# A change to a kernel

A Trainium2 kernel in Tile for eight cores. Each change is traced through the code before it is run; then its result is given, and at the end why.

## The inputs

From the reference program:

~~~python
D_MODEL = 1024
BATCH = 1
SEQ = 2048
DEPTH = 1
D_SSM = D_MODEL
SSM_HEAD_DIM = 64
SSM_HEADS = D_SSM // SSM_HEAD_DIM
SSM_GROUPS = 2
SSM_STATE = 128
CONV_WIDTH = 5
CHUNK = 128
D_XBC = D_SSM + 2 * SSM_GROUPS * SSM_STATE
ATTN_HEAD_DIM = 64
ATTN_HEADS = D_MODEL // ATTN_HEAD_DIM
ATTN_KV_HEADS = 4
D_ATTN = ATTN_HEADS * ATTN_HEAD_DIM
D_KV = ATTN_KV_HEADS * ATTN_HEAD_DIM
WINDOW = 128
BLOCK = 128
D_MIX = D_SSM + D_ATTN
D_FF = 4 * D_MODEL
EPS = 1e-6
IN_SIZES = (D_SSM, D_XBC, 2 * SSM_HEADS, D_ATTN, D_KV, D_KV)
D_IN = sum(IN_SIZES)
IN_OFFSETS = tuple(int(o) for o in np.cumsum(IN_SIZES)[:-1])
kernel_name = "hybrid_ssd_swa_encoder_layer"
_drawn_inputs = setup_float32
def setup_float32(seed: int = 0) -> dict:
    key = jax.random.key(0)
    ks = jax.random.split(key, 18)
    f32 = jnp.float32
    nrm = lambda k, shape, scale: jax.random.normal(k, shape, f32) * scale
    gain = lambda k, shape: 1.0 + 0.05 * jax.random.normal(k, shape, f32)
    dt0 = jnp.exp(jax.random.uniform(ks[5], (DEPTH, 2, SSM_HEADS), f32,
                                     jnp.log(1e-3), jnp.log(1e-1)))
    dt_bias = dt0 + jnp.log(-jnp.expm1(-dt0))
    a_log = jnp.log(jax.random.uniform(ks[6], (DEPTH, 2, SSM_HEADS), f32, 1.0, 16.0))
    return {
        "x": nrm(ks[0], (BATCH, SEQ, D_MODEL), 1.0),
        "norm_mix_pre": gain(ks[1], (DEPTH, D_MODEL)),
        "w_in": nrm(ks[2], (DEPTH, D_MODEL, D_IN), D_MODEL ** -0.5),
        "conv_w": nrm(ks[3], (DEPTH, CONV_WIDTH, D_XBC), CONV_WIDTH ** -0.5),
        "conv_b": nrm(ks[4], (DEPTH, D_XBC), 0.01),
        "dt_bias": dt_bias,
        "a_log": a_log,
        "d_skip": gain(ks[7], (DEPTH, SSM_HEADS)),
        "ssm_norm": gain(ks[8], (DEPTH, D_SSM)),
        "attn_sink": nrm(ks[9], (DEPTH, ATTN_HEADS), 0.5),
        "w_out": nrm(ks[10], (DEPTH, D_MIX, D_MODEL), D_MIX ** -0.5),
        "norm_mix_post": gain(ks[11], (DEPTH, D_MODEL)),
        "norm_mlp_pre": gain(ks[12], (DEPTH, D_MODEL)),
        "w_up": nrm(ks[13], (DEPTH, D_MODEL, D_FF), D_MODEL ** -0.5),
        "w_down": nrm(ks[14], (DEPTH, D_FF, D_MODEL), D_FF ** -0.5),
        "norm_mlp_post": gain(ks[15], (DEPTH, D_MODEL)),
    }
def setup_float32(seed=0):
    import zlib
    import numpy as np
    out = dict(_drawn_inputs(seed))
    spreads = {}
    factors = {'conv_b': 4.877, 'd_skip': 3.48, 'attn_sink': 8.0}
    for name, (base, spread) in spreads.items():
        noise = np.random.default_rng([zlib.crc32(name.encode()), seed]).standard_normal(out[name].shape)
        drawn = base * np.exp(spread * noise) if base else spread * noise
        out[name] = __import__('jax').numpy.asarray(drawn.astype(out[name].dtype))
    for name, factor in factors.items():
        out[name] = (out[name] * factor).astype(out[name].dtype)
    return out
def setup_inputs():
    return {k: jnp.asarray(v).astype(jnp.bfloat16) for k, v in setup_float32(0).items()}
~~~

## The kernel

This version passes the check below.

~~~python
import numpy as np
import ml_dtypes
import concourse.bass as bass
import concourse.tile as tile
from concourse import mybir
from concourse.libnrt import PhysicalAddress, get_dma_mask_from_physical, logical_to_physical_core_id
AF = mybir.ActivationFunctionType
OP = mybir.AluOpType
BF = mybir.dt.bfloat16
FH = mybir.dt.float16
F32 = mybir.dt.float32
EPS = 1e-6
D = 1024
NH = 16
def input_shard_spec():
    return {}
def _consts():
    i = np.arange(128)
    le = (i[:, None] <= i[None, :]).astype(np.float64)
    ge = (i[:, None] >= i[None, :]).astype(np.float64)
    lt = (i[:, None] < i[None, :]).astype(np.float64)
    gt = (i[:, None] > i[None, :]).astype(np.float64)
    cb = np.eye(128).astype(ml_dtypes.bfloat16)
    ch = np.concatenate([gt, lt, le, ge, np.ones((128, 128))], 1).astype(np.float16)
    q = i[:, None]
    k = np.arange(384)[None, :]
    dist = np.abs(k - 128 - q)
    pc = np.zeros((8, 128, 2, 384), np.float32)
    fl = np.ones((8, 128, 20), np.float32)
    for r in range(8):
        for c in range(2):
            key = (2 * r + c) * 128 + k - 128
            ok = (dist <= 128) & (key >= 0) & (key < 2048)
            pc[r, :, c] = np.where(ok, -dist, -(2.0 ** 30))
    for h in range(NH):
        slope = 2.0 ** (-8.0 * (h + 1) / NH)
        fl[:, (h % 2) * 64:(h % 2) * 64 + 64, 4 + h // 2] = 0.125 / slope
    fl[:, :, 12:] = -0.5
    fl[0, :, 0] = 0.0
    fl[7, :, 3] = 0.0
    return cb, ch, pc.astype(ml_dtypes.bfloat16), fl
def kernel(tc, ins, outs):
    nc = tc.nc
    V, S, G, T = nc.vector, nc.scalar, nc.gpsimd, nc.tensor
    cbn, chn, pcn, fln = _consts()
    cb_d = nc.inline_tensor(cbn, "c_bf")
    ch_d = nc.inline_tensor(chn, "c_fh")
    pc_d = nc.inline_tensor(pcn, "c_dist")
    fl_d = nc.inline_tensor(fln, "c_flag")
    from contextlib import ExitStack
    st = ExitStack()
    wp = st.enter_context(tc.tile_pool(name="w", bufs=6))
    cp = st.enter_context(tc.tile_pool(name="const", bufs=1))
    ps = st.enter_context(tc.psum_pool(name="ps", bufs=8))
    NB = {"pj": 2, "s": 2, "pt": 2, "sd": 2}
    def psum(tag, shape, dt=F32, name="ps"):
        return ps.tile(shape, dt, name=name, tag=tag, bufs=NB[tag])
    def flat(ap):
        return ap.rearrange("p a b -> p (a b)")
    p_small = st.enter_context(tc.tile_pool(name="small", bufs=4))
    p1c = ExitStack()
    p1 = p1c.enter_context(tc.tile_pool(name="p1", bufs=1))
    p1r = p1c.enter_context(tc.tile_pool(name="p1r", bufs=2))
    wi, wo, wu, wd = ins["w_in"][0], ins["w_out"][0], ins["w_up"][0], ins["w_down"][0]
    def w_load(src, n, name):
        k = src.shape[0] // 128
        t = wp.tile([128, k, n], BF, name=name, tag="w")
        nc.sync.dma_start(out=t[:], in_=src.rearrange("(c p) n -> p c n", p=128))
        return t
    hT = p1.tile([128, 8, 512], BF, name="hT")
    pid = nc.sync.partition_id()
    x = ins["x"]
    def k2tile(shape, name, dt=BF):
        return p1.tile(shape, dt, name=name, tag="k2", bufs=9)
    xt = [k2tile([128, D], f"x{j}") for j in range(4)]
    offs = [(pid * 256 + 1920) % 2048, pid * 256, pid * 256 + 128, (pid * 256 + 256) % 2048]
    vec = cp.tile([84, 128], BF, name="vec")
    nc.scalar.dma_start(out=vec[0:8, :], in_=ins["norm_mix_pre"][0].rearrange("(c p) -> c p", p=128))
    cb = cp.tile([128, 128], BF, name="cb")
    nc.scalar.dma_start(out=cb[:], in_=cb_d[:, :])
    nc.scalar.dma_start(out=vec[8:68, :], in_=ins["conv_w"][0].rearrange("t (c p) -> (t c) p", p=128))
    for j in (1, 2):
        nc.sync.dma_start(out=xt[j][:], in_=x[0, bass.ds(offs[j], 128), :])
    flag = cp.tile([128, 20], F32, name="flag")
    nc.sync.dma_start(out=flag[:], in_=fl_d[bass.ds(pid, 1)].rearrange("a p n -> p (a n)"))
    w_q = [w_load(wi[:, 2592:3104], 512, "w_q0")]
    for j in (0, 3):
        nc.sync.dma_start(out=xt[j][:], in_=x[0, bass.ds(offs[j], 128), :])
    w_dt = cp.tile([128, 8, 32], BF, name="w_dt")
    nc.sync.dma_start(out=w_dt[:], in_=wi[:, 2560:2592].rearrange("(c p) n -> p c n", p=128))
    w_bc = w_load(wi[:, 2048:2560], 512, "w_bc")
    ident = cb[:, 0:128]
    nhalf = flag[:, 12:20]
    nc.scalar.dma_start(out=vec[68:76, :], in_=ins["ssm_norm"][0].rearrange("(c p) -> c p", p=128))
    nc.scalar.dma_start(out=vec[76:84, :], in_=ins["norm_mlp_pre"][0].rearrange("(c p) -> c p", p=128))
    def bc_load(name, ap, n, dt=BF):
        t = cp.tile([128, n], dt, name=name)
        nc.sync.dma_start(out=t[:], in_=ap.partition_broadcast(128))
        return t
    dtb = bc_load("dtb", ins["dt_bias"][0].rearrange("a h -> (a h)"), 32)
    alg = bc_load("alg", ins["a_log"][0].rearrange("a h -> (a h)"), 32)
    ch = cp.tile([128, 640], FH, name="ch")
    nc.sync.dma_start(out=ch[:], in_=ch_d[:, :])
    gt_h, lt_h, le_h, ge_h, ones_h = (ch[:, 128 * i:128 * i + 128] for i in range(5))
    cbr = cp.tile([12, 128], BF, name="cbr")
    nc.sync.dma_start(out=cbr[:], in_=ins["conv_b"][0].rearrange("(c p) -> c p", p=128))
    dskb = cp.tile([128, 8], BF, name="dskb")
    for a in range(2):
        nc.sync.dma_start(out=dskb[64 * a:64 * a + 64, :], in_=ins["d_skip"][0].rearrange("(c a) -> a c", a=2)[a].partition_broadcast(64))
    w_q.append(w_load(wi[:, 3104:3616], 512, "w_q1"))
    w_kv = w_load(wi[:, 3616:4128], 512, "w_kv")
    dist = cp.tile([128, 2, 384], BF, name="dist")
    nc.sync.dma_start(out=dist[:], in_=pc_d[bass.ds(pid, 1)].rearrange("a p c n -> p (a c) n"))
    snk = bc_load("snk", ins["attn_sink"][0], NH)
    w_xs = [w_load(wi[:, 1024 + 512 * i:1536 + 512 * i], 512, f"w_xs{i}") for i in range(2)]
    w_z = [w_load(wi[:, 512 * i:512 * i + 512], 512, f"w_z{i}") for i in range(2)]
    w_o = [w_load(wo[512 * i:512 * i + 512, :], D, f"w_o{i}") for i in (2, 3, 0, 1)]
    vps = psum("sd", [128, 84], BF, "vps")
    T.transpose(vps[:], vec[:], ident[0:84, 0:84])
    vecT = cp.tile([128, 84], F32, name="vecT")
    V.tensor_copy(vecT[:], vps[:])
    nmix, nssm, nmlp = vecT[:, 0:8], vecT[:, 68:76], vecT[:, 76:84]
    cwh = cp.tile([128, 60], F32, name="cwh")
    V.tensor_scalar(cwh[:], vecT[:, 8:68], 0.5, None, op0=OP.mult)
    def rstd_of(ss, name, scale=1.0 / D, eps=EPS, n=1):
        v = p_small.tile([128, n], F32, name=name + "v", tag="rs_v")
        V.tensor_scalar(v[:], ss, scale, eps, op0=OP.mult, op1=OP.add)
        r = p_small.tile([128, n], F32, name=name + "r", tag="rs_r")
        G.tensor_tensor(r[:], v[:], nhalf[:, 0:n], op=OP.pow)
        return r
    hts = [k2tile([128, D], f"h{j}") for j in range(4)]
    for pair in ((1, 2), (0, 3)):
        for j in pair:
            ss = p_small.tile([128, 1], F32, name=f"ss{j}", tag="ss")
            junk = p1r.tile([128, D], BF, name=f"junk{j}", tag="r2", bufs=3)
            if j in (1, 0):
                S.activation(junk[:], xt[j][:], AF.Square, accum_out=ss[:])
            else:
                V.scalar_tensor_tensor(junk[:], xt[j][:], 1.0, xt[j][:], op0=OP.mult, op1=OP.mult, accum_out=ss[:])
            r = rstd_of(ss[:], f"rx{j}")
            if j in (0, 3):
                V.tensor_scalar(hts[j][:], xt[j][:], r[:], flag[:, j:j + 1], op0=OP.mult, op1=OP.mult)
            else:
                V.tensor_scalar(hts[j][:], xt[j][:], r[:], None, op0=OP.mult)
        for cc_ in range(2):
            tp_ = psum("s" if cc_ else "pt", [128, 4, 2, 128], BF, f"hps{pair[0]}{cc_}")
            for c4 in range(4):
                c = 4 * cc_ + c4
                for n, j in enumerate(pair):
                    T.transpose(tp_[:, c4, n, :], hts[j][:, 128 * c:128 * c + 128], ident)
                if pair[0] == 1:
                    dst, src = hT[:, c, 128:384], flat(tp_[:, c4])
                else:
                    dst, src = hT[:, c, :].rearrange("p (a b) -> p a b", b=128)[:, 0::3, :], tp_[:, c4]
                if c % 2 == 0:
                    V.tensor_scalar(dst, src, nmix[:, c:c + 1], None, op0=OP.mult)
                else:
                    S.activation(dst, src, AF.Copy, scale=nmix[:, c:c + 1])
    dps = psum("sd", [128, 2, 32], F32, "dps")
    for t in range(2):
        for c in range(8):
            T.matmul(dps[:, t, :], hT[:, c, 128 + 128 * t:256 + 128 * t], w_dt[:, c, :], start=c == 0, stop=c == 7)
    qT = p1.tile([128, 8, 256], BF, name="qT")
    def q_proj(i):
        pp = psum("pj", [128, 256], F32, f"qps{i}")
        for c in range(8):
            T.matmul(pp[:], w_q[i // 4][:, c, 128 * (i % 4):128 * (i % 4) + 128], hT[:, c, 128:384], start=c == 0, stop=c == 7)
        S.activation(qT[:, i, :], pp[:], AF.Copy, scale=flag[:, 4 + i:5 + i])
    for i in range(4):
        q_proj(i)
    u = p1.tile([128, 2, 32], F32, name="u")
    V.tensor_tensor(u[:], dps[:], dtb[:].unsqueeze(1).to_broadcast([128, 2, 32]), op=OP.add)
    au = p1.tile([128, 2, 32], F32, name="au")
    S.activation(au[:], u[:], AF.Abs)
    S.activation(au[:], au[:], AF.Exp, scale=-1.0)
    S.activation(au[:], au[:], AF.Ln, bias=1.0)
    dt = p1.tile([128, 2, 32], F32, name="dt")
    V.scalar_tensor_tensor(dt[:], u[:], 0.0, au[:], op0=OP.max, op1=OP.add)
    aexp = p1.tile([128, 32], F32, name="aexp")
    S.activation(aexp[:], alg[:], AF.Exp)
    dA0 = p1.tile([128, 2, 32], F32, name="dA0")
    V.scalar_tensor_tensor(dA0[:], dt[:], -1.0, aexp[:].unsqueeze(1).to_broadcast([128, 2, 32]), op0=OP.mult, op1=OP.mult)
    dA = p1.tile([128, 2, 32], FH, name="dA")
    V.tensor_scalar(dA[:], dA0[:], -60000.0, None, op0=OP.max)
    dAf = p1.tile([128, 2, 32], F32, name="dAf")
    V.tensor_copy(dAf[:], dA[:])
    nsnk = p1.tile([128, NH], F32, name="nsnk")
    V.tensor_scalar(nsnk[:], snk[:], -1.0, None, op0=OP.mult)
    dec = p1.tile([128, 2, 96], F32, name="dec")
    for c in range(2):
        eps_ = psum("sd", [128, 96], F32, f"eps{c}")
        T.matmul(eps_[:, 0:16], le_h, dA[:, c, 0:16], start=True, stop=True)
        T.matmul(eps_[:, 16:32], ge_h, dA[:, c, 16:32], start=True, stop=True)
        T.matmul(eps_[:, 32:48], gt_h, dA[:, c, 0:16], start=True, stop=True)
        T.matmul(eps_[:, 48:64], lt_h, dA[:, c, 16:32], start=True, stop=True)
        T.matmul(eps_[:, 64:96], ones_h, dA[:, c, :], start=True, stop=True)
        S.activation(dec[:, c, :], eps_[:], AF.Exp)
    wfb = p1.tile([128, 2, 32], F32, name="wfb")
    V.tensor_tensor(wfb[:], dec[:, :, 32:64], dt[:], op=OP.mult)
    mixT = cp.tile([128, 16, 256], BF, name="mixT")
    bcn = p1.tile([128, 4, 256], BF, name="bcn")
    xs = p1.tile([128, 8, 256], BF, name="xs")
    kT = p1.tile([128, 4, 512], BF, name="kT")
    vt = p1.tile([128, 4, 4, 65], BF, name="vt")
    def att_proj():
        for gp in range(2):
            pp = psum("pj", [128, 512], F32, f"kps{gp}")
            for c in range(8):
                T.matmul(pp[:], w_kv[:, c, 128 * gp:128 * gp + 128], hT[:, c, :], start=c == 0, stop=c == 7)
            V.tensor_copy(kT[0:64, 2 * gp, :], pp[0:64, :])
            V.tensor_copy(kT[64:128, 2 * gp + 1, :], pp[64:128, :])
            nc.scalar.dma_start(out=kT[64:128, 2 * gp, :], in_=kT[0:64, 2 * gp, :])
            nc.scalar.dma_start(out=kT[0:64, 2 * gp + 1, :], in_=kT[64:128, 2 * gp + 1, :])
        V.memset(vt[:, :, :, 64:65], 1.0)
        for j in range(4):
            pp = psum("pj", [128, 4, 64], F32, f"vps{j}")
            for c in range(8):
                T.matmul(flat(pp[:]), hT[:, c, 128 * j:128 * j + 128], w_kv[:, c, 256:512], start=c == 0, stop=c == 7)
            S.copy(vt[:, j, :, 0:64], pp[:])
        for i in range(4, 8):
            q_proj(i)
    class Att:
        def __init__(self, c, g):
            self.c, self.g = c, g
            self.sp = {}
        def score(self, j):
            c, g, h = self.c, self.g, 4 * self.g + j
            if j == 0:
                self.nm = p1r.tile([128, 4], F32, name=f"nm{c}{g}", tag="nm")
                self.P = p1r.tile([128, 4, 384], BF, name=f"P{c}{g}", tag="P", bufs=2)
            hs = slice(64 * (h % 2), 64 * (h % 2) + 64)
            self.sp[j] = psum("s", [128, 384], F32, f"sp{c}{h}")
            T.matmul(self.sp[j][:], qT[hs, h // 2, 128 * c:128 * c + 128], kT[hs, g, 128 * c:128 * c + 384], start=True, stop=True)
        def prob(self, j):
            c, g, h = self.c, self.g, 4 * self.g + j
            slope = 2.0 ** (-8.0 * (h + 1) / NH)
            sb = p1r.tile([128, 384], F32, name=f"sb{c}{h}", tag="sb", bufs=2)
            V.tensor_tensor_reduce(sb[:], self.sp[j][:], dist[:, c, :], -slope, nsnk[:, h:h + 1], OP.add, OP.min, self.nm[:, j:j + 1])
            S.activation(self.P[:, j, :], sb[:], AF.Exp, bias=self.nm[:, j:j + 1], scale=-1.0)
        def sink(self):
            c, g = self.c, self.g
            self.es = p1r.tile([128, 4], F32, name=f"es{c}{g}", tag="es")
            V.tensor_tensor(self.es[:], self.nm[:], snk[:, 4 * g:4 * g + 4], op=OP.add)
            S.activation(self.es[:], self.es[:], AF.Exp)
        def turn(self, jj, eng=None):
            c, g = self.c, self.g
            if jj == 0:
                self.PT = p1r.tile([128, 4, 3, 128], BF, name=f"PT{c}{g}", tag="PT", bufs=2)
            tp_ = psum("pt", [128, 2, 3, 128], BF, f"ptp{c}{g}{jj}")
            for j in range(2):
                for kb in range(3):
                    T.transpose(tp_[:, j, kb, :], self.P[:, 2 * jj + j, 128 * kb:128 * kb + 128], ident)
            o, i_ = self.PT[:, 2 * jj:2 * jj + 2].rearrange("p a b c -> p (a b c)"), tp_[:].rearrange("p a b c -> p (a b c)")
            if eng is None:
                eng = V if jj == 0 and g % 2 == 0 else S
            if eng is V:
                V.tensor_copy(o, i_)
            else:
                S.copy(o, i_)
        def av(self):
            c, g = self.c, self.g
            op_ = psum("pt", [128, 4, 65], F32, f"op{c}{g}")
            for j in range(4):
                for kb in range(3):
                    T.matmul(op_[:, j, :], self.PT[:, j, kb, :], vt[:, c + kb, g, :], start=kb == 0, stop=kb == 2)
            den = p1r.tile([128, 4], F32, name=f"den{c}{g}", tag="den")
            V.tensor_tensor(den[:], self.es[:], op_[:, :, 64], op=OP.add)
            V.reciprocal(den[:], den[:])
            self.ya = p1r.tile([128, 256], BF, name=f"ya{c}{g}", tag="ya")
            V.tensor_tensor(self.ya[:].rearrange("p (j d) -> p j d", j=4), op_[:, :, 0:64],
                            den[:].unsqueeze(2).to_broadcast([128, 4, 64]), op=OP.mult)
        def store(self):
            c, g = self.c, self.g
            yp = psum("pt", [128, 2, 128], BF, f"yap{c}{g}")
            for ct in range(2):
                T.transpose(yp[:, ct, :], self.ya[:, 128 * ct:128 * ct + 128], ident)
            S.copy(mixT[:, 8 + 2 * g:10 + 2 * g, 128 * c:128 * c + 128], yp[:])
    def attention(c, gs):
        for g in gs:
            at = Att(c, g)
            for j in range(4):
                at.score(j)
                at.prob(j)
            at.sink()
            at.turn(0)
            at.turn(1)
            at.av()
            at.store()
    diags = {}
    def diag_of(ct):
        dg = p1.tile([128, 5, 128], BF, name=f"diag{ct}", tag="diag", bufs=4)
        for tp in range(5):
            sc = cwh[:, tp * 12 + ct:tp * 12 + ct + 1]
            if tp == 4:
                S.activation(dg[:, tp, :], ident, AF.Copy, scale=sc)
            elif tp % 2 == 1:
                V.tensor_scalar(dg[:, tp, :], ident, sc, None, op0=OP.mult)
            else:
                G.tensor_scalar(dg[:, tp, :], ident, sc, 1.0, op0=OP.mult, op1=OP.mult)
        return dg
    def xbc(ct):
        if ct >= 8:
            w, o = w_bc, (ct - 8) * 128
        else:
            w, o = w_xs[ct // 4], (ct % 4) * 128
        dg = diag_of(ct)
        pp = psum("pj", [128, 260], F32, f"xbc{ct}")
        for c in range(8):
            T.matmul(pp[:], w[:, c, o:o + 128], hT[:, c, 126:386], start=c == 0, stop=c == 7)
        xb = p1r.tile([128, 260], BF, name=f"xb{ct}", tag="xb", bufs=3)
        if ct % 2 == 0:
            V.tensor_copy(xb[:], pp[:])
        else:
            S.copy(xb[:], pp[:])
        cps = psum("sd", [128, 256], F32, f"cps{ct}")
        for tp in range(5):
            T.matmul(cps[:], dg[:, tp, :], xb[:, tp:tp + 256], start=tp == 0, stop=False)
        T.matmul(cps[:], cbr[:], ident[0:12, ct:ct + 1].to_broadcast([12, 256]), start=False, stop=True)
        th = p1r.tile([128, 256], BF, name=f"th{ct}", tag="th", bufs=2)
        S.activation(th[:], cps[:], AF.Tanh)
        dst = bcn[:, ct - 8, :] if ct >= 8 else xs[:, ct, :]
        V.scalar_tensor_tensor(dst, th[:], 1.0, cps[:], op0=OP.add, op1=OP.mult)
    L = p1.tile([128, 2, 16, 128], BF, name="L")
    def decay_mats(c):
        for h0 in range(0, 16, 4):
            rf = p1r.tile([128, 4, 128], FH, name=f"rf{c}{h0}", tag="rf", bufs=2)
            rb = p1r.tile([128, 4, 128], FH, name=f"rb{c}{h0}", tag="rb", bufs=2)
            for j in range(4):
                sf, sb_ = dAf[:, c, h0 + j:h0 + j + 1], dAf[:, c, 16 + h0 + j:17 + h0 + j]
                V.tensor_scalar(rf[:, j, :], le_h, sf, None, op0=OP.mult)
                if j == 0:
                    V.tensor_scalar(rb[:, j, :], ge_h, sb_, None, op0=OP.mult)
                else:
                    G.tensor_scalar(rb[:, j, :], ge_h, sb_, 1.0, op0=OP.mult, op1=OP.mult)
            ep = psum("pt", [128, 4, 128], F32, f"ep{c}{h0}")
            T.matmul(flat(ep[:]), gt_h, flat(rf[:]), start=True, stop=False)
            T.matmul(flat(ep[:]), lt_h, flat(rb[:]), start=False, stop=True)
            S.activation(L[:, c, h0:h0 + 4, :], ep[:], AF.Exp)
    V.tensor_scalar(cbr[:], cbr[:], 0.5, None, op0=OP.mult)
    dskf = p1.tile([128, 8], F32, name="dskf")
    V.tensor_copy(dskf[:], dskb[:])
    snd = p1.tile([128, 8, 264], BF, name="snd", tag="snd")
    s0 = p1.tile([128, 2, 1024], BF, name="s0")
    sndv = snd[:, :, 0:256].rearrange("p r (d f) -> p r d f", d=2)
    CBm, Bt = [], []
    for ct in (8, 9, 10, 11):
        xbc(ct)
    att_proj()
    decay_mats(0)
    for c in range(2):
        sl = slice(128 * c, 128 * c + 128)
        btp = psum("sd", [128, 256], BF, f"btp{c}")
        for g in range(2):
            T.transpose(btp[:, 128 * g:128 * g + 128], bcn[:, g, sl], ident)
        bt = p1.tile([128, 256], BF, name=f"bt{c}")
        V.tensor_copy(bt[:], btp[:])
        Bt.append(bt)
        cbp = psum("sd", [128, 2, 128], F32, f"cbp{c}")
        for g in range(2):
            T.matmul(cbp[:, g, :], bcn[:, g, sl], bcn[:, 2 + g, sl], start=True, stop=True)
        cbm = p1.tile([128, 2, 2, 128], BF, name=f"cbm{c}")
        V.tensor_tensor(cbm[:, 0], cbp[:], le_h.unsqueeze(1).to_broadcast([128, 2, 128]), op=OP.mult)
        V.tensor_tensor(cbm[:, 1], cbp[:], ge_h.unsqueeze(1).to_broadcast([128, 2, 128]), op=OP.mult)
        CBm.append(cbm)
    X = [k2tile([128, NH, 64], f"X{c}") for c in range(2)]
    XW = [[k2tile([128, NH, 64], f"xw{d}{c}") for d in range(2)] for c in range(2)]
    XF = [[k2tile([128, NH, 64], f"x{d}{c}") for d in range(2)] for c in range(2)]
    def xmul(eng, out, c, g, coef):
        hh = slice(8 * g, 8 * g + 8)
        eng.tensor_tensor(out[:, hh, :], X[c][:, hh, :], coef[:, hh].unsqueeze(2).to_broadcast([128, 8, 64]), op=OP.mult)
    for g in range(2):
        xbc(4 * g)
        xbc(4 * g + 1)
        attention(0, [2 * g])
        xbc(4 * g + 2)
        xbc(4 * g + 3)
        attention(0, [2 * g + 1])
        if g == 0:
            decay_mats(1)
        tg = "sd" if g else "pt"
        for c in range(2):
            xp = psum(tg, [128, 512], BF, f"xp{c}{g}")
            for ct in range(4):
                T.transpose(xp[:, 128 * ct:128 * ct + 128], xs[:, 4 * g + ct, 128 * c:128 * c + 128], ident)
            S.copy(flat(X[c][:, 8 * g:8 * g + 8, :]), xp[:])
            xmul(V, XW[c][0], c, g, wfb[:, c, 0:16])
            xmul(G, XW[c][1], c, g, wfb[:, c, 16:32])
        for d in range(2):
            first, second = (0, 1) if d == 0 else (1, 0)
            fa = psum(tg, [128, 8, 64], F32, f"sa{d}{g}")
            T.matmul(flat(fa[:]), Bt[first][:, 128 * g:128 * g + 128], flat(XW[first][d][:, 8 * g:8 * g + 8, :]), start=True, stop=True)
            fb = psum(tg, [128, 8, 64], F32, f"sb{d}{g}")
            T.matmul(flat(fb[:]), Bt[second][:, 128 * g:128 * g + 128], flat(XW[second][d][:, 8 * g:8 * g + 8, :]), start=True, stop=True)
            S.copy(s0[:, d, 512 * g:512 * g + 512], flat(fa[:]))
            tm = p1r.tile([128, 8, 64], F32, name=f"stm{d}{g}", tag="pt", bufs=1)
            V.tensor_tensor(tm[:], fa[:],
                            dec[:, second, 64 + 16 * d + 8 * g:64 + 16 * d + 8 * g + 8].unsqueeze(2).to_broadcast([128, 8, 64]),
                            op=OP.mult)
            V.tensor_tensor(sndv[:, 4 * g:4 * g + 4, d, :], tm[:].rearrange("p (r a) b -> p r (a b)", a=2),
                            fb[:].rearrange("p (r a) b -> p r (a b)", a=2), op=OP.add)
    dprod = p1.tile([128, 2, 16], F32, name="dprod")
    V.tensor_tensor(flat(dprod[:]), dec[:, 0, 64:96], dec[:, 1, 64:96], op=OP.mult)
    dpv = dprod[:].rearrange("p d (r a) -> p r d a", a=2)
    dhi = snd[:, :, 256:260].rearrange("p r (d a) -> p r d a", d=2)
    V.tensor_copy(dhi, dpv)
    V.tensor_tensor(snd[:, :, 260:264].rearrange("p r (d a) -> p r d a", d=2), dpv, dhi, op=OP.subtract)
    for c in range(2):
        for d in range(2):
            for g in range(2):
                xmul(G, XF[c][d], c, g, dt[:, c, 16 * d:16 * d + 16])
    dskd = p1.tile([128, 8, 128], BF, name="dskd")
    for ct in range(8):
        S.activation(dskd[:, ct, :], ident, AF.Copy, scale=dskf[:, ct:ct + 1])
    rcv = p1.tile([128, 8, 264], BF, name="rcv")
    grp = [list(range(8))]
    with tc.collective(replica_groups=grp, shared_outs=[rcv[:]], sems=1) as cc:
        (sem,) = cc.sems
        cc.remote_dma_broadcast_einops(rcv[:], snd[:], remote_sem=sem, rearrange="R p S f -> S p R f")
        cc.wait_inc(sem, 16, acquire=[rcv[:]])
    ret = p1.tile([128, 8, 2, 2, 64], BF, name="ret", tag="snd")
    rv = rcv[:, :, 0:256].rearrange("p r (d a f) -> p r d a f", d=2, a=2)
    rdt = p1.tile([128, 8, 4], F32, name="rdt")
    rd = rdt[:].rearrange("p r (d a) -> p r d a", d=2)
    rcv2 = p1.tile([128, 8, 256], BF, name="rcv2")
    pv = rcv2[:].rearrange("p r (d f) -> p r d f", d=2)
    def scan():
        G.memset(ret[:, 0, 0], 0.0)
        G.memset(ret[:, 7, 1], 0.0)
        V.tensor_tensor(rdt[:], rcv[:, :, 256:260], rcv[:, :, 260:264], op=OP.add)
        for i in range(7):
            for d in range(2):
                r, to = (i, i + 1) if d == 0 else (7 - i, 6 - i)
                if i == 0:
                    V.tensor_copy(ret[:, to, d], rv[:, r, d])
                else:
                    for a in range(2):
                        V.scalar_tensor_tensor(ret[:, to, d, a], ret[:, r, d, a], rd[:, r, d, a:a + 1], rv[:, r, d, a],
                                               op0=OP.mult, op1=OP.add)
    def exchange_back():
        with tc.collective(replica_groups=grp, shared_outs=[rcv2[:]], sems=1) as cc:
            (sem,) = cc.sems
            cc.remote_dma_broadcast_einops(rcv2[:], ret[:].rearrange("p r d a f -> p r (d a f)"), remote_sem=sem,
                                           rearrange="R p S f -> S p R f")
            cc.wait_inc(sem, 16, acquire=[rcv2[:]])
    eoff = p1.tile([128, 2, 32], F32, name="eoff")
    for d in range(2):
        first, second = (0, 1) if d == 0 else (1, 0)
        dd = slice(16 * d, 16 * d + 16)
        V.tensor_copy(eoff[:, first, dd], dec[:, first, dd])
        V.tensor_tensor(eoff[:, second, dd], dec[:, second, dd], dec[:, first, 64 + 16 * d:80 + 16 * d], op=OP.mult)
    zg = [p1.tile([128, D], BF, name=f"zg{t}") for t in range(2)]
    zp = {}
    def gate_mm(t, i):
        zp[t, i] = psum("pj", [128, 512], F32, f"zps{t}{i}")
        for c in range(8):
            T.matmul(zp[t, i][:], hT[:, c, 128 + 128 * t:256 + 128 * t], w_z[i][:, c, :], start=c == 0, stop=c == 7)
        zp[t, i, "th"] = th = p1r.tile([128, 512], BF, name=f"zth{t}{i}", tag="yc", bufs=2)
        S.activation(th[:], zp[t, i][:], AF.Tanh, scale=0.5)
    def gate_mul(t, i):
        V.scalar_tensor_tensor(zg[t][:, 512 * i:512 * i + 512], zp[t, i, "th"][:], 1.0, zp[t, i][:], op0=OP.add, op1=OP.mult)
    ydiag, Ms, yz, sq = {}, {}, {}, {}
    def state_mm(c, g, d, state, tag="s"):
        op_ = psum(tag, [128, 8, 64], F32, f"yo{c}{g}{d}")
        T.matmul(flat(op_[:]), bcn[:, 2 + g, 128 * c:128 * c + 128], state, start=True, stop=True)
        return op_
    def state_scale(c, g, d, op_, decay):
        t = p1r.tile([128, 8, 64], BF, name=f"yt{c}{g}{d}", tag=f"yt{d}", bufs=2 - d)
        V.tensor_tensor(t[:], op_[:], decay[:, c, 16 * d + 8 * g:16 * d + 8 * g + 8].unsqueeze(2).to_broadcast([128, 8, 64]), op=OP.mult)
        return t
    def state_acc(c, g, t, last):
        T.matmul(flat(ydiag[c, g][:]), ident, flat(t[:]), start=False, stop=last)
    def decay_mul(c, g, eng):
        for q in range(2):
            h0 = 8 * g + 4 * q
            Mf = p1r.tile([128, 4, 128], BF, name=f"Mf{c}{h0}", tag="Mf", bufs=2)
            Mb = p1r.tile([128, 4, 128], BF, name=f"Mb{c}{h0}", tag="Mb", bufs=2)
            for d, M in ((0, Mf), (1, Mb)):
                eng.tensor_tensor(M[:], L[:, c, h0:h0 + 4, :], CBm[c][:, d, g, :].unsqueeze(1).to_broadcast([128, 4, 128]), op=OP.mult)
            Ms[c, g, q] = (Mf, Mb)
    def ssd_diag(c, g):
        sl = slice(128 * c, 128 * c + 128)
        yp = ydiag[c, g] = psum("sd", [128, 8, 64], F32, f"yp{c}{g}")
        for q in range(2):
            Mf, Mb = Ms[c, g, q]
            for j in range(4):
                h = 8 * g + 4 * q + j
                if j % 2 == 0:
                    T.matmul(flat(yp[:, 4 * q + j:4 * q + j + 2, :]), xs[:, h // 2, sl], dskd[:, h // 2, :], start=(q == 0 and j == 0), stop=False)
                T.matmul(yp[:, 4 * q + j, :], Mf[:, j, :], XF[c][0][:, h, :], start=False, stop=False)
                T.matmul(yp[:, 4 * q + j, :], Mb[:, j, :], XF[c][1][:, h, :], start=False, stop=False)
    def state_local(c, tag):
        d = 0 if c == 1 else 1
        ops = [state_mm(c, g, d, s0[:, d, 512 * g:512 * g + 512], tag) for g in range(2)]
        for g in range(2):
            state_acc(c, g, state_scale(c, g, d, ops[g], dec), False)
    def gated(c, g):
        if g == 0:
            sq[c] = p_small.tile([128, 2], F32, name=f"yss2{c}", tag="ss2")
            yz[c] = p1r.tile([128, NH, 64], BF, name=f"yz{c}", tag="r2", bufs=3)
        hh = slice(8 * g, 8 * g + 8)
        V.tensor_tensor(yz[c][:, hh, :], ydiag[c, g][:], zg[c][:].rearrange("p (h d) -> p h d", d=64)[:, hh, :], op=OP.mult)
        junk = p1r.tile([128, 512], BF, name=f"yjunk{c}{g}", tag="yc", bufs=2)
        S.activation(junk[:], flat(yz[c][:, hh, :]), AF.Square, accum_out=sq[c][:, g:g + 1])
    def ssd_off(c, fill):
        o = [state_mm(c, 0, d, pv[:, 0:4, d, :]) for d in range(2)]
        t = [state_scale(c, 0, d, o[d], eoff) for d in range(2)]
        fill(2)
        state_acc(c, 0, t[0], False)
        o = [state_mm(c, 1, 0, pv[:, 4:8, 0, :])]
        state_acc(c, 0, t[1], True)
        o.append(state_mm(c, 1, 1, pv[:, 4:8, 1, :]))
        t = [state_scale(c, 1, 0, o[0], eoff)]
        gated(c, 0)
        t.append(state_scale(c, 1, 1, o[1], eoff))
        fill(2)
        state_acc(c, 1, t[0], False)
        fill(3)
        state_acc(c, 1, t[1], True)
        gated(c, 1)
    def ssd_rstd(c):
        ss = p_small.tile([128, 1], F32, name=f"yss{c}", tag="ss")
        V.tensor_tensor(ss[:], sq[c][:, 0:1], sq[c][:, 1:2], op=OP.add)
        return rstd_of(ss[:], f"ry{c}", scale=1.0 / D, eps=4 * EPS)
    def ssd_norm(c, r, tag):
        sl = slice(128 * c, 128 * c + 128)
        yn = p1r.tile([128, D], BF, name=f"yn{c}", tag="r2", bufs=3)
        V.tensor_scalar(yn[:], flat(yz[c][:]), r[:], None, op0=OP.mult)
        yp2 = psum(tag, [128, 8, 128], BF, f"ysp{c}")
        for ct in range(8):
            T.transpose(yp2[:, ct, :], yn[:, 128 * ct:128 * ct + 128], ident)
        V.tensor_tensor(mixT[:, 0:4, sl], yp2[:, 0:4], nssm[:, 0:4].unsqueeze(2).to_broadcast([128, 4, 128]), op=OP.mult)
        for ct in range(4, 8):
            S.activation(mixT[:, ct, sl], yp2[:, ct, :], AF.Copy, scale=nssm[:, ct:ct + 1])
    x1 = [cp.tile([128, D], F32, name=f"x1_{t}") for t in range(2)]
    h2T = cp.tile([128, 8, 256], BF, name="h2T")
    def post_a(t, halves, wb, nm):
        ss2 = p_small.tile([128, 2], F32, name=f"{nm}ss{t}", tag="ss2")
        pws = []
        for i in range(2):
            jk = cp.tile([128, 512], BF, name=f"{nm}jk{t}{i}", tag="h2")
            S.activation(jk[:], halves[i][:], AF.Square, accum_out=ss2[:, i:i + 1])
            pw = cp.tile([128, 512], F32, name=f"{nm}pw{t}{i}", tag="pw", bufs=2)
            V.tensor_tensor(pw[:], halves[i][:], wb[:, 512 * i:512 * i + 512], op=OP.mult)
            pws.append(pw)
        ss = p_small.tile([128, 1], F32, name=f"{nm}s{t}", tag="ss")
        V.tensor_tensor(ss[:], ss2[:, 0:1], ss2[:, 1:2], op=OP.add)
        return pws, rstd_of(ss[:], f"{nm}r{t}")
    def post_b(pr, resid, out_t):
        pws, r = pr
        for i in range(2):
            s = slice(512 * i, 512 * i + 512)
            V.scalar_tensor_tensor(out_t[:, s], pws[i][:], r[:], resid[:, s], op0=OP.mult, op1=OP.add)
    def post(t, halves, wb, resid, out_t, nm):
        post_b(post_a(t, halves, wb, nm), resid, out_t)
    mx = {}
    def mix_part(t, n, i):
        if t not in mx:
            mx[t] = [psum("pj", [128, 512], F32, f"mx{t}{i_}") for i_ in range(2)]
        T.matmul(mx[t][i][:], mixT[:, (n + 8) % 16, 128 * t:128 * t + 128], w_o[n // 4][:, n % 4, 512 * i:512 * i + 512], start=n == 0, stop=n == 15)
    def h2_rstd(t):
        ss2 = p_small.tile([128, 2], F32, name=f"h2ss{t}", tag="ss2")
        for i in range(2):
            jk = cp.tile([128, 512], BF, name=f"h2jk{t}{i}", tag="h2")
            S.activation(jk[:], x1[t][:, 512 * i:512 * i + 512], AF.Square, accum_out=ss2[:, i:i + 1])
        ss = p_small.tile([128, 1], F32, name=f"h2s{t}", tag="ss")
        V.tensor_tensor(ss[:], ss2[:, 0:1], ss2[:, 1:2], op=OP.add)
        return rstd_of(ss[:], f"h2r{t}")
    def h2_out(t, r):
        tk = slice(128 * t, 128 * t + 128)
        h2 = cp.tile([128, D], BF, name=f"h2_{t}", tag="h2")
        V.tensor_scalar(h2[:, 0:512], x1[t][:, 0:512], r[:], None, op0=OP.mult)
        S.activation(h2[:, 512:1024], x1[t][:, 512:1024], AF.Copy, scale=r[:])
        for i in range(2):
            hp = psum("pt", [128, 4, 128], BF, f"h2p{t}{i}")
            for ct in range(4):
                T.transpose(hp[:, ct, :], h2[:, 512 * i + 128 * ct:512 * i + 128 * ct + 128], ident)
            if i == 0:
                V.tensor_tensor(h2T[:, 0:4, tk], hp[:], nmlp[:, 0:4].unsqueeze(2).to_broadcast([128, 4, 128]), op=OP.mult)
            else:
                for ct in range(4):
                    S.activation(h2T[:, 4 + ct, tk], hp[:, ct, :], AF.Copy, scale=nmlp[:, 4 + ct:5 + ct])
    wpost = k2tile([128, D], "wpost")
    nc.sync.dma_start(out=wpost[:], in_=ins["norm_mix_post"][0].partition_broadcast(128))
    xres = [None, k2tile([128, D], "xr1"), k2tile([128, D], "xr2")]
    for j in (1, 2):
        nc.sync.dma_start(out=xres[j][:], in_=x[0, bass.ds(offs[j], 128), :])
    fillers = []
    def fill(n):
        for _ in range(min(n, len(fillers))):
            fillers.pop(0)()
    def mix_fill(t, ns):
        fillers.extend((lambda n=n, i=i: mix_part(t, n, i)) for i in range(2) for n in ns)
    ET = mybir.EngineType
    with tc.manual_schedule(engines={ET.PE, ET.DVE, ET.Activation}):
        at = [Att(1, g) for g in range(4)]
        at[0].score(0)
        at[0].score(1)
        at[0].prob(0)
        at[0].prob(1)
        gate_mm(0, 0)
        at[0].score(2)
        at[0].score(3)
        at[0].prob(2)
        at[0].prob(3)
        at[0].sink()
        gate_mul(0, 0)
        gate_mm(0, 1)
        at[0].turn(0)
        at[0].turn(1, S)
        decay_mul(0, 1, V)
        gate_mul(0, 1)
        ssd_diag(0, 1)
        at[0].av()
        at[1].score(0)
        at[1].score(1)
        decay_mul(0, 0, G)
        scan()
        exchange_back()
        gate_mm(1, 0)
        at[0].store()
        gate_mm(1, 1)
        ssd_diag(0, 0)
        at[1].prob(0)
        at[1].prob(1)
        at[1].score(2)
        at[1].score(3)
        gate_mul(1, 0)
        gate_mul(1, 1)
        at[1].prob(2)
        at[1].prob(3)
        at[1].sink()
        state_local(0, "pt")
        mix_fill(0, range(8))
        fill(2)
        at[1].turn(0, S)
        fill(2)
        at[1].turn(1, S)
        fill(2)
        ssd_off(0, fill)
        at[1].av()
        r = ssd_rstd(0)
        at[2].score(0)
        at[2].score(1)
        at[2].prob(0)
        at[2].prob(1)
        at[1].store()
        at[2].score(2)
        ssd_norm(0, r, "pt")
        fill(99)
        at[2].score(3)
        at[2].prob(2)
        at[2].prob(3)
        at[2].sink()
        decay_mul(1, 0, G)
        mix_fill(0, range(8, 16))
        fill(4)
        at[3].score(0)
        at[3].score(1)
        at[2].turn(0, S)
        at[3].prob(0)
        fill(3)
        at[2].turn(1, S)
        at[3].prob(1)
        fill(3)
        at[3].score(2)
        at[3].score(3)
        at[2].av()
        at[3].prob(2)
        at[3].prob(3)
        at[3].sink()
        fill(99)
        at[2].store()
        pr = post_a(0, mx[0], wpost, "mx")
        ssd_diag(1, 0)
        decay_mul(1, 1, V)
        at[3].turn(0, S)
        at[3].turn(1, S)
        post_b(pr, xres[1], x1[0])
        ssd_diag(1, 1)
        at[3].av()
        r2 = h2_rstd(0)
        state_local(1, "s")
        at[3].store()
        mix_fill(1, range(8))
        ssd_off(1, fill)
        r = ssd_rstd(1)
        h2_out(0, r2)
        fill(99)
        ssd_norm(1, r, "s")
        mix_fill(1, range(8, 16))
        fill(99)
        post(1, mx[1], wpost, xres[2], x1[1], "mx")
        h2_out(1, h2_rstd(1))
    p1c.close()
    p2 = st.enter_context(tc.tile_pool(name="p2", bufs=1, reuse_waits="tile"))
    fT = p2.tile([128, 32, 256], BF, name="fT")
    w_u = [w_load(wu[:, 512 * i:512 * i + 512], 512, f"w_u{i}") for i in range(8)]
    w_d = []
    for i in range(8):
        t = p2.tile([128, 4, D], BF, name=f"w_d{i}")
        nc.sync.dma_start(out=t[:], in_=wd[512 * i:512 * i + 512, :].rearrange("(c p) n -> p c n", p=128))
        w_d.append(t)
    wmlp = p2.tile([128, D], BF, name="wmlp")
    nc.sync.dma_start(out=wmlp[:], in_=ins["norm_mlp_post"][0].partition_broadcast(128))
    def up(f, tk, n):
        pp = psum(("sd", "s")[f % 2], [128, 2, n], F32, f"up{f}_{tk.start}")
        for a in range(2):
            ff = 2 * f + a
            for c in range(8):
                T.matmul(pp[:, a, :], w_u[ff // 4][:, c, 128 * (ff % 4):128 * (ff % 4) + 128], h2T[:, c, tk], start=c == 0, stop=c == 7)
        rl = p2.tile([128, 2, n], F32, name=f"rl{f}_{tk.start}", tag="rl", bufs=3)
        S.activation(rl[:], pp[:], AF.Relu)
        V.tensor_tensor(fT[:, 2 * f:2 * f + 2, tk], rl[:], pp[:], op=OP.mult)
    NS = 8
    for tk in (slice(0, 128), slice(128, 256)):
        for f in range(NS):
            up(f, tk, 128)
    for f in range(NS, 16):
        up(f, slice(0, 256), 256)
    dst = outs[0][0].rearrange("(r t p) f -> t p r f", r=8, t=2)
    every = [p2.tile([128, 7, D], BF, name=f"every{t}") for t in range(2)]
    for t in range(2):
        for r in range(7):
            V.memset(every[t][:, r, :], 0.0)
    def gather(cc, t, yo):
        for arm in tc.SwitchCoreId([mybir.EngineType.Pool], n=256):
            rank = arm.logical % 8
            def phys(r):
                return logical_to_physical_core_id(arm.logical - rank + r, arm.node_id_4)
            if rank == 0:
                cc.wait_entry_barrier(synchronizes=[every[t][:]])
                total = sum(bin(get_dma_mask_from_physical(phys(r), phys(0))).count("1") for r in range(1, 8))
                for i in range(2):
                    cc.wait_inc(cc.sems[2 * t + i], total, acquire=[every[t][:, :, 512 * i:512 * i + 512]])
            else:
                pa = PhysicalAddress.from_phys(phys(0), node_id=arm.node_id_4)
                for i in range(2):
                    s = slice(512 * i, 512 * i + 512)
                    cc.remote_dma(every[t][:, rank - 1, s], yo[:, s], remote_sem=cc.sems[2 * t + i], pid=pa.pnc, routing_id=pa.rid,
                                  dma_engine_mask=get_dma_mask_from_physical(phys(rank), phys(0)))
    with tc.collective(replica_groups=grp, shared_outs=[every[0][:], every[1][:]], sems=4) as cc:
        for t in range(2):
            tk = slice(128 * t, 128 * t + 128)
            halves = []
            for i in range(2):
                pp = psum("pj" if t == 0 else "pt", [128, 512], F32, f"dn{t}{i}")
                for k in range(32):
                    T.matmul(pp[:], fT[:, k, tk], w_d[k // 4][:, k % 4, 512 * i:512 * i + 512], start=k == 0, stop=k == 31)
                halves.append(pp)
            yo = p2.tile([128, D], BF, name=f"yo{t}", tag="yo")
            post(t, halves, wmlp, x1[t], yo, "dn")
            nc.scalar.dma_start(out=dst[t, :, 0, :], in_=yo[:])
            gather(cc, t, yo)
            for i in range(2):
                s = slice(512 * i, 512 * i + 512)
                nc.sync.dma_start(out=dst[t, :, 1:8, s], in_=every[t][:, :, s])
    st.close()
~~~

## The check

Each version is built for the chip and then run in the instruction-level simulator with its race detector on. The run must end, and the outputs must be finite and agree with the reference within bounds. A version can fail by a data race, a semaphore race, a deadlock, NaN or inf, wrong values, a read of memory that it has not written, or a refusal by the build. The simulator fills memory that was never written with NaN and refuses most reads of bytes that still belong to an earlier tile. Tile gives a tile its slot at its first write; tiles of one tag take their slots in the order in which the code first writes them, while other ready work may be reordered; a deadlock over slots is found when the kernel is built.

## Change 1, to the kernel above

~~~diff
--- before.py
+++ after.py
@@ -62,10 +62,13 @@
     p1 = p1c.enter_context(tc.tile_pool(name="p1", bufs=1))
     p1r = p1c.enter_context(tc.tile_pool(name="p1r", bufs=2))
     wi, wo, wu, wd = ins["w_in"][0], ins["w_out"][0], ins["w_up"][0], ins["w_down"][0]
-    def w_load(src, n, name):
+    def w_load(src, n, name, after=None):
         k = src.shape[0] // 128
         t = wp.tile([128, k, n], BF, name=name, tag="w")
-        nc.sync.dma_start(out=t[:], in_=src.rearrange("(c p) n -> p c n", p=128))
+        dm = nc.sync.dma_start(out=t[:], in_=src.rearrange("(c p) n -> p c n", p=128))
+        if after is not None:
+            tc.add_manual_dep(dm.ins, after.ins.name, mybir.DependencyInfo(mybir.DependencyClass.Sync, mybir.DependencyReason.DATA),
+                              reason="weights behind the state exchange")
         return t
     hT = p1.tile([128, 8, 512], BF, name="hT")
     pid = nc.sync.partition_id()
@@ -458,10 +461,11 @@
         S.activation(th[:], zp[t, i][:], AF.Tanh, scale=0.5)
     def gate_mul(t, i):
         V.scalar_tensor_tensor(zg[t][:, 512 * i:512 * i + 512], zp[t, i, "th"][:], 1.0, zp[t, i][:], op0=OP.add, op1=OP.mult)
-    ydiag, Ms, yz, sq = {}, {}, {}, {}
+    ydiag, Ms, yz, sq, off_mm = {}, {}, {}, {}, {}
     def state_mm(c, g, d, state, tag="s"):
         op_ = psum(tag, [128, 8, 64], F32, f"yo{c}{g}{d}")
-        T.matmul(flat(op_[:]), bcn[:, 2 + g, 128 * c:128 * c + 128], state, start=True, stop=True)
+        op_mm = T.matmul(flat(op_[:]), bcn[:, 2 + g, 128 * c:128 * c + 128], state, start=True, stop=True)
+        off_mm[c, g, d, tag] = op_mm
         return op_
     def state_scale(c, g, d, op_, decay):
         t = p1r.tile([128, 8, 64], BF, name=f"yt{c}{g}{d}", tag=f"yt{d}", bufs=2 - d)
@@ -488,11 +492,11 @@
                     T.matmul(flat(yp[:, 4 * q + j:4 * q + j + 2, :]), xs[:, h // 2, sl], dskd[:, h // 2, :], start=(q == 0 and j == 0), stop=False)
                 T.matmul(yp[:, 4 * q + j, :], Mf[:, j, :], XF[c][0][:, h, :], start=False, stop=False)
                 T.matmul(yp[:, 4 * q + j, :], Mb[:, j, :], XF[c][1][:, h, :], start=False, stop=False)
-    def state_local(c, tag):
+    def local_mm(c, g, tag):
         d = 0 if c == 1 else 1
-        ops = [state_mm(c, g, d, s0[:, d, 512 * g:512 * g + 512], tag) for g in range(2)]
-        for g in range(2):
-            state_acc(c, g, state_scale(c, g, d, ops[g], dec), False)
+        return state_mm(c, g, d, s0[:, d, 512 * g:512 * g + 512], tag)
+    def local_add(c, g, op_):
+        state_acc(c, g, state_scale(c, g, 0 if c == 1 else 1, op_, dec), False)
     def gated(c, g):
         if g == 0:
             sq[c] = p_small.tile([128, 2], F32, name=f"yss2{c}", tag="ss2")
@@ -605,12 +609,14 @@
         at[0].sink()
         gate_mul(0, 0)
         gate_mm(0, 1)
+        decay_mul(0, 1, V)
         at[0].turn(0)
         at[0].turn(1, S)
-        decay_mul(0, 1, V)
         gate_mul(0, 1)
         ssd_diag(0, 1)
+        o1 = local_mm(0, 1, "s")
         at[0].av()
+        local_add(0, 1, o1)
         at[1].score(0)
         at[1].score(1)
         decay_mul(0, 0, G)
@@ -620,71 +626,76 @@
         at[0].store()
         gate_mm(1, 1)
         ssd_diag(0, 0)
+        o0 = local_mm(0, 0, "pt")
+        local_add(0, 0, o0)
         at[1].prob(0)
         at[1].prob(1)
+        gate_mul(1, 0)
+        mix_fill(0, range(8))
+        fill(4)
+        ssd_off(0, fill)
+        gate_mul(1, 1)
+        r = ssd_rstd(0)
         at[1].score(2)
         at[1].score(3)
-        gate_mul(1, 0)
-        gate_mul(1, 1)
         at[1].prob(2)
         at[1].prob(3)
+        fill(3)
+        ssd_norm(0, r, "pt")
         at[1].sink()
-        state_local(0, "pt")
-        mix_fill(0, range(8))
-        fill(2)
         at[1].turn(0, S)
-        fill(2)
+        fill(99)
         at[1].turn(1, S)
-        fill(2)
-        ssd_off(0, fill)
-        at[1].av()
-        r = ssd_rstd(0)
+        mix_fill(0, range(8, 16))
         at[2].score(0)
         at[2].score(1)
         at[2].prob(0)
         at[2].prob(1)
-        at[1].store()
+        fill(4)
+        at[1].av()
         at[2].score(2)
-        ssd_norm(0, r, "pt")
-        fill(99)
+        fill(2)
         at[2].score(3)
         at[2].prob(2)
+        fill(2)
+        at[1].store()
         at[2].prob(3)
         at[2].sink()
         decay_mul(1, 0, G)
-        mix_fill(0, range(8, 16))
-        fill(4)
+        fill(2)
         at[3].score(0)
-        at[3].score(1)
         at[2].turn(0, S)
         at[3].prob(0)
-        fill(3)
+        fill(2)
+        at[3].score(1)
+        at[3].prob(1)
         at[2].turn(1, S)
-        at[3].prob(1)
-        fill(3)
+        fill(2)
         at[3].score(2)
+        at[3].prob(2)
+        fill(99)
+        at[2].av()
         at[3].score(3)
-        at[2].av()
-        at[3].prob(2)
         at[3].prob(3)
         at[3].sink()
-        fill(99)
+        pr = post_a(0, mx[0], wpost, "mx")
         at[2].store()
-        pr = post_a(0, mx[0], wpost, "mx")
         ssd_diag(1, 0)
+        at[3].turn(0, S)
         decay_mul(1, 1, V)
-        at[3].turn(0, S)
         at[3].turn(1, S)
         post_b(pr, xres[1], x1[0])
+        o = [local_mm(1, g, "s") for g in range(2)]
         ssd_diag(1, 1)
         at[3].av()
+        local_add(1, 0, o[0])
+        local_add(1, 1, o[1])
         r2 = h2_rstd(0)
-        state_local(1, "s")
         at[3].store()
         mix_fill(1, range(8))
         ssd_off(1, fill)
+        h2_out(0, r2)
         r = ssd_rstd(1)
-        h2_out(0, r2)
         fill(99)
         ssd_norm(1, r, "s")
         mix_fill(1, range(8, 16))
@@ -694,7 +705,7 @@
     p1c.close()
     p2 = st.enter_context(tc.tile_pool(name="p2", bufs=1, reuse_waits="tile"))
     fT = p2.tile([128, 32, 256], BF, name="fT")
-    w_u = [w_load(wu[:, 512 * i:512 * i + 512], 512, f"w_u{i}") for i in range(8)]
+    w_u = [w_load(wu[:, 512 * i:512 * i + 512], 512, f"w_u{i}", off_mm[0, 0, 1, "s"] if i == 0 else None) for i in range(8)]
     w_d = []
     for i in range(8):
         t = p2.tile([128, 4, D], BF, name=f"w_d{i}")
~~~

### Trace

1. The diff, hunk by hunk.
- `w_load` gains `after`, a manual Sync edge on a weight DMA (pool `w`, tag "w", 6 slots).
- `state_mm` records its matmul in `off_mm[c, g, d, tag]`.
- `state_local` is split into `local_mm` (PSUM tag "s" or "pt") and `local_add` (tags "yt0"/"yt1", accumulating into `ydiag`).
- In the first schedule part, `decay_mul(0, 1, V)` moves ahead of the turns, and `local_mm(0, 1, "s")` and its add go round `at[0].av()`.
- In the second part, `local_mm(0, 0, "pt")` moves up, `ssd_off(0, fill)` moves far up, `gate_mul(1, 1)` lands behind it, and the fills and attention pieces are re-spaced (tags "pj", "s", "pt", "yc", "r2").
- For c = 1, `local_mm` goes ahead of `ssd_diag(1, 1)`, and `h2_out(0, r2)` ahead of `ssd_rstd(1)`.
- `w_u[0]` takes `off_mm[0, 0, 1, "s"]` as its `after`.

2. Manual edge. Is the key present, and which matmul is it? `ssd_off(0, ...)` calls `state_mm(0, 0, 1, pv...)` with the default tag "s", which writes key (0,0,1,"s"). The local one for g = 0 uses "pt", so it has another key. The local (0,1,1,"s") is later overwritten by `ssd_off`, but nothing reads that key. The argument order is DMA first and matmul name second, read with the reason text as the DMA waiting. `w_u0` is the 13th tile of tag "w" (w_q0, w_bc, w_q1, w_kv, two w_xs, two w_z, four w_o come before), so it takes the slot of the 7th, `w_z0`, last read in `gate_mm(1, 0)`. That read precedes `ssd_off(0)` on TensorE, and the matmul recorded there waits for neither the `w_u0` DMA nor anything that needs it, so the edge itself adds no cycle.

3. First schedule part, tag "s". `sp` tiles of `at[0]` for j = 2, 3 hold the two slots until `prob(2)` and `prob(3)`. `o1` takes the first, `at[1].score(0)` the second, and `at[1].score(1)` takes the slot of `o1`, freed by the vector multiply in `local_add(0, 1, o1)`, which is written before that score. TensorE order is av, accumulate, scores; VectorE order is the av arithmetic, then the scale. No back edge arises.

4. Accumulation in `ydiag[0, 1]`. Does `local_add` come before the start matmul? `ssd_diag(0, 1)` carries `start=(q == 0 and j == 0)` and stands above `local_add(0, 1, o1)`; `state_acc(..., False)` follows. For g = 0, `ssd_diag(0, 0)` precedes `local_add(0, 0, o0)` likewise. The two `ydiag` tiles take both "sd" slots, which are separate banks. Closed.

5. Tag "pt" up to `o0`. turn(0) takes slot 1, turn(1) slot 2, av slot 1, store slot 2, and `o0` slot 1 once the av arithmetic has read it. All those readers are written earlier. Tag "yt1" has `bufs=2 - d` = 1: its first tile is read by `state_acc(0, 1)` before the second is scaled. Closed.

6. Tag "pj", `NB` value 2. First writes in code order: zps00, zps01, zps10, zps11, then the `mx` tiles. With slots A and B: zps00 = A, zps01 = B, zps10 = A (after `gate_mul(0, 0)`), zps11 = B (after `gate_mul(0, 1)`). Then `mx[0][0]` needs A, freed by `gate_mul(1, 0)`, and `mx[0][1]` needs B, freed by the last reader of zps11. That reader is the multiply in `gate_mul(1, 1)`: `zp[t, i, "th"][:], 1.0, zp[t, i][:]`. The tanh in `gate_mm(1, 1)` is only the earlier reader.

7. Who writes `mx[0][1]` first, and when? `mix_fill` builds `for i in range(2) for n in ns`, with i outer, so entries 0 to 7 are i = 0 with n = 0..7, and entries 8 to 15 are i = 1. Popping by hand:
- `fill(4)` before `ssd_off`: i = 0, n = 0..3. The first writes slot A, freed by `gate_mul(1, 0)` just above.
- first `fill(2)` in `ssd_off`: i = 0, n = 4, 5.
- second `fill(2)`: i = 0, n = 6, 7.
- `fill(3)`: i = 1, n = 0, 1, 2. Its first matmul is the first write of `mx[0][1]`.

So the first write of `mx[0][1]` sits inside `ssd_off(0, fill)`, between `state_acc(c, 1, t[0], False)` and `state_acc(c, 1, t[1], True)`.

8. Can slot B be free by then? VectorE order in the changed text is: `gate_mul(1, 0)`, the scales of `ssd_off`, `gated(0, 0)`, a scale, `gated(0, 1)`, and only then `gate_mul(1, 1)`. `gated(0, 1)` reads `ydiag[0, 1]` in `V.tensor_tensor(yz[c][:, hh, :], ydiag[c, g][:], ...)`, so it waits for `state_acc(0, 1, t[1], True)`. That matmul stands behind the three fills on TensorE. The chain is:
- TensorE, `mx[0][1]` n = 0, waits for slot B, i.e. for `gate_mul(1, 1)` on VectorE.
- VectorE, `gate_mul(1, 1)`, stands behind `gated(0, 1)`.
- VectorE, `gated(0, 1)`, waits for `state_acc(0, 1, t[1], True)`.
- TensorE, that matmul, stands behind `mx[0][1]` n = 0.

It is a closed cycle.

9. Could either engine step round it? The block is `tc.manual_schedule(engines={ET.PE, ET.DVE, ET.Activation})`, which takes both engines in the written order, so the scheduler does not lift `gate_mul(1, 1)`. On chip, the Trainium skill's TensorE page says MATMULs start and complete in program order, with only LDWEIGHTS pulled ahead, and that the VectorE queue is strict FIFO. The other slot gives no way out: A holds `mx[0][0]`, whose accumulation continues through n = 8..15 and `post_a`. Before the change the same 16 fillers also reached i = 1 inside `ssd_off`, but both gate multiplies stood above `mix_fill`, so B was released first. The cycle follows from the move of `gate_mul(1, 1)`.

10. Tag "yc", 2 slots, as a second candidate. `yjunk00` takes the slot of zth10; `yjunk01` can take that of `yjunk00`, which nothing reads, while zth11, read by `gate_mul(1, 1)`, holds the other. ScalarE need not wait for that multiply, and VectorE needs nothing from the ScalarE square into `yjunk01` to reach it. This tag makes no cycle of its own.

11. Remaining places. `mixT` tiles 8..15 for the first 128 tokens were written by `attention(0, ...)`, and tiles 0..7 by `ssd_norm(0, r, "pt")` before the second `mix_fill` is popped. In the c = 1 part, the two `local_mm(1, g, "s")` take slots freed by `at[3].prob(2)` and `prob(3)`, and their adds come after both diagonals. `h2_out(0, r2)` uses "pt" tiles after `at[3].store()`. These close.

12. Weighing. One fault stands: both "pj" slots are held when `mx[0][1]` must first be written, and the only release lies behind work that needs a later matmul. It is fixed by written order, not by timing, and would be met while slots are being assigned in the build. The remaining doubt is whether the manual order is strict on VectorE. The forecast is a deadlock over the "pj" slots.

Verdict before the run: it deadlocks (chance of passing: 4 in 100).

### Result

The version deadlocked.

~~~text
concourse.bass_interp.DeadlockException: Deadlock detected!
Tile mx01_1539 (needed by I-1572, InstMatmult from kernel.py::563) is waiting for a slot of tag 'pj' of pool 'ps' (bufs=2); all of that tag's slots are held by mx00_1538, zps11_1494.
Tile w_u2_2058 (needed by I-2059, InstDMACopy from kernel.py::68) is waiting for a slot of tag 'w' of pool 'w' (bufs=6); all of that tag's slots are held by w_o0_169, w_o1_171, w_o2_165, w_o3_167, w_u0_2054, w_u1_2056.
If the tiles on a line above must be live at the same time, raise bufs= for their tag or give some of them another tag.
Core 0, ins I-1573, InstMatmult from kernel.py::563 deadlocked waiting for instruction I-1572, InstMatmult from kernel.py::563 to start in instruction I-1573
Core 0, ins I-1574, InstMatmult from kernel.py::563 deadlocked waiting for instruction I-1573, InstMatmult from kernel.py::563 to start in instruction I-1574
Core 0, ins I-1575, InstMatmult from kernel.py::475 deadlocked waiting for instruction I-1574, InstMatmult from kernel.py::563 to start in instruction I-1575
Core 0, ins I-1576, InstTensorTensor from kernel.py::505 deadlocked waiting for instruction I-1575, InstMatmult from kernel.py::475 to complete in instruction I-1576
Core 0, ins I-1578, InstActivation from kernel.py::507 deadlocked waiting for instruction I-1576, InstTensorTensor from kernel.py::505 to complete in instruction I-1578
Core 0, ins I-1579, InstTensorScalarPtr from kernel.py::463 deadlocked waiting for instruction I-1576, InstTensorTensor from kernel.py::505 to start in instruction I-1579
Core 0, ins I-1581, InstTensorTensor from kernel.py::526 deadlocked waiting for instruction I-1578, InstActivation from kernel.py::507 to complete in instruction I-1581
Core 0, ins I-1581, InstTensorTensor from kernel.py::526 deadlocked waiting for instruction I-1579, InstTensorScalarPtr from kernel.py::463 to start in instruction I-1581
[cut]
~~~

## Trying a fix

Steps 7 and 8 found this fault. The message's first line matches them: mx01_1539, needed by I-1572, waits for tag 'pj', whose slots mx00_1538 and zps11_1494 hold; I-1579 at line 463 is the gate multiply that would free zps11. The repair must issue it before ssd_off(0, fill).

~~~diff
--- before.py
+++ after.py
@@ -634,6 +634,6 @@
         mix_fill(0, range(8))
         fill(4)
+        gate_mul(1, 1)
         ssd_off(0, fill)
-        gate_mul(1, 1)
         r = ssd_rstd(0)
         at[1].score(2)
~~~

On VectorE the last read of zps11 now stands ahead of all of ssd_off(0, fill), and it needs only the matmuls and tanh of gate_mm(1, 1), written earlier. The eleventh-hour slot wait of mx01 is then on past work. No tile, count or space is added. The "yc" slots of yjunk00 and yjunk01 are also released earlier. What remains is a second fault hidden behind the first, such as the manual edge of w_u0 or a later tag order; recounting them shows none. Chance of passing: 90 in 100.

The patched version passed the check.

The pass confirms that the early read of `zps11` ends the deadlock and that no further fault stops this check; the patched version was not run on a chip. The patch cures the fault and gives up one part of the change, `gate_mul(1, 1)` behind `ssd_off(0, fill)`. Directly under `gate_mul(1, 0)` would also serve. That the repair must stand before `ssd_off(0, fill)` was too strict: any place ahead of `gated(0, 1)` in VectorE's order, even inside `ssd_off`, breaks this cycle. The "yc" remark made before the run of the patch is half false: `yjunk00` takes the slot that `gate_mul(1, 0)` frees, and that line did not move.

## Why change 1 failed

The rule comes from the code and the message: in the `tc.manual_schedule` block TensorE and VectorE keep written order, and a tile's first write needs a free slot, so the last reader of the slot's old tile must not wait, directly or through the written order of an engine, for that first write. In the passing kernel both gate multiplies stood above `mix_fill(0, range(8))`, so both slots could be freed before any i = 1 part was popped.

On a chip. The build stops while the instructions are being ordered, so no program exists and nothing reaches a chip.

The trace in hindsight. The forecast was right, by the right cause. Steps 6 to 8 decided it, and they hold: two 'pj' slots, the pops 4 + 2 + 2 that leave i = 1 to `fill(3)`, and the four-link cycle.

Step 9 leaned on `manual_schedule` keeping VectorE's written order, and step 12 left that open; the message settles it, since I-1579 waits for I-1576 to start. Step 10's "yc" tag is not reported as a cycle of its own. Step 2's manual edge is not blamed, and the patched version passed with that edge in place. The trace named no second fault, and the run of the patched version showed none.

To carry over. When a slot's last reader is moved behind a block that pops queued matmuls in a manually ordered schedule, count the pops to the first write that needs that slot. Then check that neither the reader nor anything ahead of it on its own engine waits for that write or for a matmul written after it.
